# A change to a kernel

A Trainium2 kernel in Tile for eight cores. Each change is traced through the code before it is run; then its result is given, and at the end why.

## The inputs

From the reference program:

~~~python
D_MODEL = 1024
BATCH = 1
SEQ = 2048
DEPTH = 1
DEC_BATCH = 1
DEC_SEQ = 256
PAST_LEN = 128
D_PLE = 256
CHUNK = 64
N_DIR = 2
EPS = 1e-6
GLA_HEADS = 4
GLA_KEY = D_MODEL // 2
GLA_VAL = D_MODEL
GLA_DK = GLA_KEY // GLA_HEADS
GLA_DV = GLA_VAL // GLA_HEADS
GLA_RANK = 16
GLA_TAU = 16.0
SSD_WIDTH = D_MODEL
SSD_HEADDIM = 64
SSD_HEADS = SSD_WIDTH // SSD_HEADDIM
SSD_GROUPS = 4
SSD_HPG = SSD_HEADS // SSD_GROUPS
SSD_STATE = 128
SSD_CONV = 5
SSD_XBC = SSD_WIDTH + 2 * SSD_GROUPS * SSD_STATE
MIX_WIDTH = GLA_VAL + SSD_WIDTH
SPLIT_SIZES = (GLA_KEY, GLA_KEY, GLA_VAL, GLA_VAL, N_DIR * GLA_RANK,
               SSD_WIDTH, SSD_XBC, N_DIR * SSD_HEADS)
IN_WIDTH = (2 * GLA_KEY + 2 * GLA_VAL + N_DIR * GLA_RANK
            + SSD_WIDTH + SSD_XBC + N_DIR * SSD_HEADS)
kernel_name = "hybrid_gla_ssd_parallel_encoder"
_drawn_inputs = setup_float32
def setup_float32(seed: int = 0) -> dict:
    key = jax.random.key(0)
    ks = jax.random.split(key, 24)
    nrm = jax.random.normal
    f32 = jnp.float32
    dt0 = jnp.exp(jax.random.uniform(ks[12], (DEPTH, N_DIR, SSD_HEADS), f32,
                                     float(np.log(1e-3)), float(np.log(1e-1))))
    return {
        "x_prompt": nrm(ks[0], (BATCH, SEQ, D_MODEL), f32),
        "x_sample": nrm(ks[1], (DEC_BATCH, DEC_SEQ, D_MODEL), f32),
        "p_prompt": nrm(ks[2], (DEPTH, BATCH, SEQ, D_PLE), f32),
        "p_sample": nrm(ks[3], (DEPTH, DEC_BATCH, DEC_SEQ, D_PLE), f32),
        "norm_g": 1.0 + 0.02 * nrm(ks[4], (DEPTH, D_MODEL), f32),
        "w_in": nrm(ks[5], (DEPTH, D_MODEL, IN_WIDTH), f32) * D_MODEL ** -0.5,
        "w_gla_gate": nrm(ks[6], (DEPTH, N_DIR, GLA_RANK, GLA_KEY), f32) * GLA_RANK ** -0.5,
        "b_gla_gate": 0.1 * nrm(ks[7], (DEPTH, N_DIR, GLA_KEY), f32),
        "gla_onorm_g": 1.0 + 0.02 * nrm(ks[8], (DEPTH, GLA_DV), f32),
        "conv_w": nrm(ks[9], (DEPTH, SSD_CONV, SSD_XBC), f32) * SSD_CONV ** -0.5,
        "conv_b": 0.02 * nrm(ks[10], (DEPTH, SSD_XBC), f32),
        "dt_bias": dt0 + jnp.log(-jnp.expm1(-dt0)),
        "a_log": jnp.log(jax.random.uniform(ks[11], (DEPTH, N_DIR, SSD_HEADS), f32, 1.0, 16.0)),
        "d_skip": 1.0 + 0.1 * nrm(ks[13], (DEPTH, SSD_HEADS), f32),
        "ssd_norm_g": 1.0 + 0.02 * nrm(ks[14], (DEPTH, SSD_WIDTH), f32),
        "w_out": nrm(ks[15], (DEPTH, MIX_WIDTH, D_MODEL), f32) * MIX_WIDTH ** -0.5,
        "w_ple_gate": nrm(ks[16], (DEPTH, D_MODEL, D_MODEL), f32) * D_MODEL ** -0.5,
        "w_ple_proj": nrm(ks[17], (DEPTH, D_PLE, D_MODEL), f32) * D_PLE ** -0.5,
        "ple_norm_g": 1.0 + 0.02 * nrm(ks[18], (DEPTH, D_MODEL), f32),
        "final_norm_g": 1.0 + 0.02 * nrm(ks[19], (D_MODEL,), f32),
    }
def setup_float32(seed=0):
    import zlib
    import numpy as np
    out = dict(_drawn_inputs(seed))
    spreads = {}
    factors = {'norm_g': 2.942,
     'b_gla_gate': 4.23,
     'gla_onorm_g': 23.759,
     'conv_b': 20.976,
     'ssd_norm_g': 42.888,
     'ple_norm_g': 200.0,
     'final_norm_g': 22.763,
     'd_skip': 63.655}
    for name, (base, spread) in spreads.items():
        noise = np.random.default_rng([zlib.crc32(name.encode()), seed]).standard_normal(out[name].shape)
        drawn = base * np.exp(spread * noise) if base else spread * noise
        out[name] = __import__('jax').numpy.asarray(drawn.astype(out[name].dtype))
    for name, factor in factors.items():
        out[name] = (out[name] * factor).astype(out[name].dtype)
    return out
def setup_inputs():
    return {k: jnp.asarray(v).astype(jnp.bfloat16) for k, v in setup_float32(0).items()}
~~~

## The kernel

This version passes the check below. Parts that the changes do not touch are left out, as marked.

~~~python
import contextlib
import numpy as np
import ml_dtypes
import concourse.bass as bass
from concourse import mybir
from concourse.expressions import smax, smin
BF = mybir.dt.bfloat16
F32 = mybir.dt.float32
AF = mybir.ActivationFunctionType
ALU = mybir.AluOpType
EPS = 1e-6
NT = 288
CH = [(0, 32), (32, 128), (160, 128)]
GROUPS = [list(range(8))]
def input_shard_spec():
    return {}
def _consts():
    i = np.arange(128)
    P, F = i[:, None], i[None, :]
    cols, off, n = [], {}, 0
    def put(name, a):
        nonlocal n
        full = np.zeros((128, a.shape[1]), np.float32)
        full[: a.shape[0]] = a
        off[name] = n
        n += a.shape[1]
        cols.append(full)
# ... lines 28 to 33 left out
    for T in (32, 128):
# ... lines 35 to 44 left out
def _sel():
    t = np.zeros((8, 128, 37), np.float32)
    for r in range(8):
        o = 0 if r == 0 else 2
        for i in range(32):
            t[r, i + o, i] = 1.0
        if r > 0:
            t[r, 0, 32] = t[r, 1, 33] = 1.0
        if r < 7:
            t[r, 34, 34] = t[r, 35, 35] = 1.0
            t[r, :, 36] = 1.0
    return t.astype(ml_dtypes.bfloat16)
def _weave(*streams):
    live = [[g, n] for g, n in streams]
    while live:
        for s in list(live):
            for _ in range(s[1]):
                if next(s[0], "end") == "end":
                    live.remove(s)
                    break
def _mix(main, side, n):
    while next(main, "end") != "end":
        for _ in range(n):
            next(side, None)
def kernel(tc, ins, outs):
# ... lines 70 to 74 left out
    V, S_, G, PE = nc.vector, nc.scalar, nc.gpsimd, nc.tensor
    w_in = ins["w_in"][0].rearrange("(k p) n -> p k n", p=128)
    es = contextlib.ExitStack()
    with es:
        cp = es.enter_context(tc.tile_pool(name="const", bufs=1))
        ap = es.enter_context(tc.tile_pool(name="act", bufs=1))
        pp = es.enter_context(tc.tile_pool(name="ps", bufs=5, space=bass.MemoryType.PSUM))
        tp = es.enter_context(tc.tile_pool(name="tmp", bufs=2))
        wst = es.enter_context(tc.tile_pool(name="wst", bufs=4))
        ss_ = contextlib.ExitStack()
        xp = ss_.enter_context(tc.tile_pool(name="xch", bufs=1))
        stp = ss_.enter_context(tc.tile_pool(name="stp", bufs=4))
        nb = {"pj": 3, "ps": 3, "py": 2}
        turn = [0]
        def bank(tag):
            if tag is None:
                turn[0] += 1
                return "py" if turn[0] % 5 in (1, 3) and turn[0] < 10000 else "ps"
            return tag
        def psum(tag=None):
            tag = bank(tag)
            return pp.tile([128, 512], F32, name="ps", tag=tag, bufs=nb[tag])
        def psum16(tag=None):
            tag = bank(tag)
            return pp.tile([128, 1024], BF, name="psb", tag=tag, bufs=nb[tag])
        x0 = ap.tile([36, 1024], BF, name="x0")
        x1 = ap.tile([128, 1024], BF, name="x1")
        x2 = ap.tile([128, 1024], BF, name="x2")
        pe_t = ap.tile([128, 768], BF, name="pe_t")
# ... lines 104 to 110 left out
        cst = cp.tile([128, ncol], BF, name="cst")
        sel = cp.tile([128, 37], BF, name="sel")
        nc.scalar.dma_start(out=cst[:], in_=cdr[:, :])
        nc.gpsimd.dma_start(out=sel[:], in_=fdr[bass.ds(pid, 1), :, :].rearrange("o p c -> (o p) c"))
        with tc.If(pid < 7) as cmp:
            nc.sync.dma_start(out=x1[:], in_=xpr[bass.ds(mrow, 128), :])
            nc.sync.dma_start(out=x2[:], in_=xpr[bass.ds(mrow + 128, 128), :])
            nc.gpsimd.dma_start(out=ps_[1], in_=ppr[bass.ds(mrow, 128), :])
            nc.gpsimd.dma_start(out=ps_[2], in_=ppr[bass.ds(mrow + 128, 128), :])
        with cmp.Else():
            nc.sync.dma_start(out=x1[:], in_=xsm[0:128, :])
            nc.sync.dma_start(out=x2[:], in_=xsm[128:256, :])
            nc.gpsimd.dma_start(out=ps_[1], in_=psm[0:128, :])
            nc.gpsimd.dma_start(out=ps_[2], in_=psm[128:256, :])
        nc.sync.dma_start(out=x0[0:34, :], in_=xpr[bass.ds(smax(base - 2, 0), 34), :])
        nc.sync.dma_start(out=x0[34:36, :], in_=xpr[bass.ds(smin(base + 288, 2046), 2), :])
        def C(name, rows, w, c0=0):
            return cst[0:rows, co[name] + c0 : co[name] + c0 + w]
        mh = cp.tile([128, 4], F32, name="mh")
        G.memset(mh[:], -0.5)
        prm = cp.tile([128, 256], BF, name="prm")
        V.memset(prm[:], 0.0)
        wg = cp.tile([33, 1024], BF, name="wg")
        V.memset(wg[:], 0.0)
        wsm = cp.tile([128, 8, 64], BF, name="wsm")
        r0 = 0
        for nm, n in (("norm_g", 8), ("gla_onorm_g", 2), ("ssd_norm_g", 8), ("ple_norm_g", 8)):
            nc.gpsimd.dma_start(out=prm[r0 : r0 + n, 128:256], in_=ins[nm][0].rearrange("(t p) -> t p", p=128))
            r0 += n
        nc.sync.dma_start(out=wsm[:, :, 0:32], in_=w_in[:, :, 3072:3104])
        nc.sync.dma_start(out=wsm[:, :, 32:64], in_=w_in[:, :, 6176:6208])
        gw, gb = ins["w_gla_gate"][0], ins["b_gla_gate"][0]
        for d in range(2):
            nc.sync.dma_start(out=wg[d * 16 : d * 16 + 16, d * 512 : d * 512 + 512], in_=gw[d])
        nc.sync.dma_start(out=wg[32:33, :], in_=gb.rearrange("d k -> (d k)").unsqueeze(0))
        dtb = cp.tile([128, 32], BF, name="dtb")
        nc.sync.dma_start(out=dtb[:], in_=ins["dt_bias"][0].rearrange("d h -> (d h)").partition_broadcast(128))
        alg = cp.tile([128, 32], BF, name="alg")
        dsk = cp.tile([2, 8], BF, name="dsk")
        gfin = cp.tile([128, 1024], BF, name="gfin")
        def late_params(first):
            q = [
                nc.gpsimd.dma_start(out=alg[:], in_=ins["a_log"][0].rearrange("d h -> (d h)").partition_broadcast(128)),
                nc.gpsimd.dma_start(out=prm[0:80, 0:128], in_=ins["conv_w"][0].rearrange("k (t p) -> (k t) p", p=128)),
                nc.gpsimd.dma_start(out=prm[80:96, 0:128], in_=ins["conv_b"][0].rearrange("(t p) -> t p", p=128)),
                nc.gpsimd.dma_start(out=ps_[0][0:32, :], in_=ppr[bass.ds(base, 32), :]),
                nc.gpsimd.dma_start(out=gfin[:], in_=ins["final_norm_g"][:].partition_broadcast(128)),
            ]
            with nc.allow_non_contiguous_dma("16 values"):
                q.append(nc.gpsimd.dma_start(out=dsk[:], in_=ins["d_skip"][0].rearrange("(t h) -> h t", h=2)))
            for i in q:
                after(i, first)
        ones = cp.tile([128, 128], BF, name="ones")
        V.memset(ones[:], 1.0)
        flf = cp.tile([128, 1], F32, name="flf")
        flag = flf[:, 0:1]
        def after(a, b):
            tc.add_manual_dep(a.ins, b.ins.name, mybir.DependencyInfo(mybir.DependencyClass.NoSync, mybir.DependencyReason.DATA))
        def wload(col, n=512):
            w = wst.tile([128, 8, 512], BF, name="w", tag="w")
            nc.sync.dma_start(out=w[:, :, 0:n], in_=w_in[:, :, col : col + n])
            return w
        wk = wload(512)
        wv = [wload(1024), wload(1536)]
        uT = ap.tile([128, 8, 292], BF, name="uT", tag="uT")
        uTp = ap.tile([128, 8, 296], BF, name="uTp", tag="s1")
        sq3 = cp.tile([128, 3], F32, name="sq3")
        rms = cp.tile([128, 3], F32, name="rms")
        rlo = cp.tile([128, 3], F32, name="rlo")
        rhb = cp.tile([128, 3], BF, name="rhb")
        V.memset(sq3[:], 1024.0)
        for t in (1, 2, 0):
            n = xs[t].shape[0]
            jk = tp.tile([128, 1024], BF, name="jk", tag="t2k", bufs=6)
            S_.activation(out=jk[0:n, :], in_=xs[t][:], func=AF.Square, accum_out=sq3[0:n, t : t + 1])
        V.tensor_scalar(out=rms[:], in0=sq3[:], scalar1=1.0 / 1024, scalar2=EPS, op0=ALU.mult, op1=ALU.add)
        late_params(G.tensor_tensor(out=rms[:], in0=rms[:], in1=mh[:, 0:3], op=ALU.pow))
        V.tensor_copy(rhb[:], rms[:])
        V.tensor_tensor(out=rlo[:], in0=rms[:], in1=rhb[:], op=ALU.subtract)
        dm = []
        for t in (0, 1, 2):
            n = xs[t].shape[0]
            i_ = sel[0:36, 0:36] if t == 0 else C("id", 128, 128)
            pair = []
            for s in (rms, rlo):
                m_ = tp.tile([128, 128], BF, name="dm", tag="m1", bufs=12)
                V.tensor_scalar(out=m_[0:n, 0:n], in0=i_, scalar1=s[0:n, t : t + 1], scalar2=None, op0=ALU.mult)
                pair.append(m_)
            dm.append(pair)
        V.tensor_copy(flf[:], sel[:, 36:37])
        prT = cp.tile([128, 256], F32, name="prT")
# ... lines 202 to 207 left out
        goT = lambda k: prT[:, 136 + k : 137 + k]
        gsT = lambda k: prT[:, 138 + k : 139 + k]
        gpT = lambda k: prT[:, 146 + k : 147 + k]
        for k in range(8):
# ... lines 212 to 220 left out
            if k % 2 == 0:
                V.tensor_scalar(out=uT[:, k, :], in0=ps[:, 0:292], scalar1=ngT(k), scalar2=None, op0=ALU.mult)
            else:
                S_.activation(out=uT[:, k, :], in_=ps[:, 0:292], func=AF.Copy, scale=ngT(k))
        def rinv(ps, n, name, dep=None):
            r = tp.tile([128, NT], F32, name=name, tag="rinv")
            for i in (
                S_.activation(out=r[:], in_=ps[:, 0:NT], func=AF.Ln, scale=1.0 / n, bias=EPS),
                S_.activation(out=r[:], in_=r[:], func=AF.Exp, scale=-0.5),
            ):
                if dep is not None:
                    after(i, dep)
            return r
        def projT(w, c0, M=128, pad=False):
            ps = psum("pj")
            N = 296 if pad else NT
            for k in range(8):
                rhs = uTp[:, k, :] if pad else uT[:, k, 0:NT]
                PE.matmul(ps[0:M, 0:N], lhsT=w[:, k, c0 : c0 + M], rhs=rhs, start=(k == 0), stop=(k == 7))
            return ps
        lrT = ap.tile([33, NT], BF, name="lrT")
        V.memset(lrT[:], 1.0)
        ps = projT(wsm, 0, M=32)
        V.tensor_copy(lrT[0:32, :], ps[0:32, 0:NT])
        sp = ap.tile([128, 3, 1024], BF, name="sp", tag="s4")
        dt = ap.tile([128, 3, 32], F32, name="dt")
        ab = ap.tile([128, 3, 32], BF, name="ab")
        af = ap.tile([128, 3, 32], F32, name="af")
        Am = cp.tile([128, 32], F32, name="Am")
        spl = []
        for c, (o, T) in enumerate(CH):
            ps = psum()
            for k in range(8):
                PE.matmul(ps[0:T, 0:32], lhsT=uT[:, k, o : o + T], rhs=wsm[:, k, 32:64], start=(k == 0), stop=(k == 7))
            V.tensor_tensor(out=dt[0:T, c, :], in0=ps[0:T, 0:32], in1=dtb[0:T, :], op=ALU.add)
            spl.append(S_.activation(out=dt[0:T, c, :], in_=dt[0:T, c, :], func=AF.Softplus))
            for d in range(2):
                ps = psum()
                PE.matmul(ps[0:T, :], lhsT=lrT[0:33, o : o + T], rhs=wg[0:33, d * 512 : d * 512 + 512], start=True, stop=True)
                spl.append(S_.activation(out=sp[0:T, c, d * 512 : d * 512 + 512], in_=ps[0:T, :], func=AF.Softplus, scale=-1.0))
        ea = S_.activation(out=Am[:], in_=alg[:], func=AF.Exp)
        for i in spl:
            after(ea, i)
        for c, (o, T) in enumerate(CH):
            V.scalar_tensor_tensor(out=af[0:T, c, :], in0=dt[0:T, c, :], scalar=-1.0, in1=Am[0:T, :], op0=ALU.mult, op1=ALU.mult)
            V.tensor_copy(ab[0:T, c, :], af[0:T, c, :])
        for dst, src, n in ((2, 0, 32), (38, 32, 256), (0, 288, 2), (294, 290, 2)):
            V.tensor_copy(uTp[:, :, dst : dst + n], uT[:, :, src : src + n])
        for dst, src in ((34, 32), (36, 30)):
            V.tensor_scalar(out=uTp[:, :, dst : dst + 2], in0=uT[:, :, src : src + 2], scalar1=flag, scalar2=None, op0=ALU.mult)
        qf = ap.tile([128, 2, 4, NT], BF, name="qf", tag="s8")
        kf = ap.tile([128, 2, 4, NT], BF, name="kf", tag="s9")
        ex = ap.tile([128, 2, 4, 9], F32, name="ex")
        v = ap.tile([128, 3, 1024], BF, name="v", tag="v")
        tail = ap.tile([128, 3, 32], F32, name="tail")
        dtt = ap.tile([128, 3, 32], F32, name="dtt")
        Ds = ap.tile([128, 3, 32], F32, name="Ds")
        Ee = [ap.tile([T, 16 * T], BF, name="E%d" % c, tag="E%d" % c) for c, (o, T) in enumerate(CH)]
        def kv_stream():
            for h in range(4):
                ps = projT(wk, h * 128)
                for d in range(2):
                    V.tensor_tensor(out=kf[:, d, h, :], in0=ps[:, 0:NT], in1=kf[:, d, h, :], op=ALU.mult)
                yield
            for j in range(2):
                for c, (o, T) in enumerate(CH):
                    ps = psum("pj")
                    for k in range(8):
                        PE.matmul(ps[0:T, :], lhsT=uT[:, k, o : o + T], rhs=wv[j][:, k, :], start=(k == 0), stop=(k == 7))
                    V.tensor_copy(v[0:T, c, j * 512 : j * 512 + 512], ps[0:T, :])
                    yield
        def gate_stream():
            for h in range(4):
                for d in range(2):
                    nm = "fb"[d]
                    ps = psum()
                    for c, (o, T) in enumerate(CH):
                        l = sp[0:T, c, d * 512 + h * 128 : d * 512 + h * 128 + 128]
                        PE.matmul(ps[:, o : o + T], lhsT=l, rhs=C("c%s%d" % (nm, T), T, T), start=True, stop=True)
                        PE.matmul(ps[:, NT + 3 * c : NT + 3 * c + 3], lhsT=l, rhs=C("x%s%d" % (nm, T), T, 3), start=True, stop=True)
                    after(S_.activation(out=kf[:, d, h, :], in_=ps[:, 0:NT], func=AF.Exp, scale=-1.0), ea)
                    S_.activation(out=qf[:, d, h, :], in_=ps[:, 0:NT], func=AF.Exp)
                    S_.activation(out=ex[:, d, h, :], in_=ps[:, NT : NT + 9], func=AF.Exp)
                yield
            V.tensor_scalar(out=ex[:, 0, :, 1:3], in0=ex[:, 0, :, 1:3], scalar1=flag, scalar2=None, op0=ALU.mult)
            V.tensor_scalar(out=ex[:, 1, :, 4:6], in0=ex[:, 1, :, 4:6], scalar1=flag, scalar2=None, op0=ALU.mult)
        def decay_stream():
            for c, (o, T) in enumerate(CH):
                ps = psum()
                PE.matmul(ps[0:T, 0:16], lhsT=C("gt", T, T), rhs=ab[0:T, c, 0:16], start=True, stop=True)
                PE.matmul(ps[0:T, 16:32], lhsT=C("lt", T, T), rhs=ab[0:T, c, 16:32], start=True, stop=True)
                PE.matmul(ps[:, 32:64], lhsT=ones[0:T, :], rhs=ab[0:T, c, :], start=True, stop=True)
                S_.activation(out=tail[0:T, c, :], in_=ps[0:T, 0:32], func=AF.Exp)
                S_.activation(out=Ds[:, c, :], in_=ps[:, 32:64], func=AF.Exp)
            for q, m_ in ((tail, 32), (Ds, 128)):
                V.tensor_scalar(out=q[0:m_, 0, 0:16], in0=q[0:m_, 0, 0:16], scalar1=flf[0:m_, 0:1], scalar2=None, op0=ALU.mult)
                V.tensor_scalar(out=q[:, 1, 16:32], in0=q[:, 1, 16:32], scalar1=flag, scalar2=None, op0=ALU.mult)
            for c, (o, T) in enumerate(CH):
                V.tensor_tensor(out=dtt[0:T, c, :], in0=tail[0:T, c, :], in1=dt[0:T, c, :], op=ALU.mult)
            yield
            for g in range(4):
                for c, (o, T) in enumerate(CH):
                    pe_ = psum()
                    for hh in range(4):
                        h = g * 4 + hh
                        la = tp.tile([128, 128], BF, name="la", tag="m1", bufs=12)
                        lb = tp.tile([128, 128], BF, name="lb", tag="m1", bufs=12)
# ... lines 328 to 331 left out
                        PE.matmul(oc, lhsT=lb[0:T, 0:T], rhs=C("ge", T, T), start=False, stop=True)
                    S_.activation(out=Ee[c][:, g * 4 * T : (g + 1) * 4 * T], in_=pe_[0:T, 0 : 4 * T], func=AF.Exp)
                    yield
        _weave((gate_stream(), 1), (kv_stream(), 1), (decay_stream(), 1))
        ed = [ap.tile([128, 8, NT], BF, name="ed0"), ap.tile([128, 8, NT], BF, name="ed1", tag="s4")]
        for d in range(2):
            abx = []
            for c, (o, T) in enumerate(CH):
                a_ = tp.tile([128, 1024], BF, name="abx", tag="t2k", bufs=6)
                G.tensor_copy(a_[0:T, :].rearrange("p (h e) -> p h e", e=64), ab[0:T, c, d * 16 : d * 16 + 16].unsqueeze(2).to_broadcast([T, 16, 64]))
                abx.append(a_)
            for t in range(8):
                ps = psum()
                for c, (o, T) in enumerate(CH):
                    PE.matmul(ps[:, o : o + T], lhsT=abx[c][0:T, t * 128 : t * 128 + 128], rhs=C("le" if d == 0 else "ge", T, T), start=True, stop=True)
                S_.activation(out=ed[d][:, t, :], in_=ps[:, 0:NT], func=AF.Exp)
        de = ap.tile([128, 4, 8], F32, name="de")
        V.tensor_scalar(out=de[:, 0, :], in0=ed[0][:, :, 31], scalar1=flag, scalar2=None, op0=ALU.mult)
        V.tensor_tensor(out=de[:, 1, :], in0=ed[0][:, :, 159], in1=de[:, 0, :], op=ALU.mult)
        V.tensor_copy(de[:, 2, :], ed[1][:, :, 160])
        V.scalar_tensor_tensor(out=de[:, 3, :], in0=ed[1][:, :, 32], scalar=flag, in1=de[:, 2, :], op0=ALU.mult, op1=ALU.mult)
# ... lines 353 to 357 left out
        dT = cp.tile([128, 8], F32, name="dT")
        V.tensor_copy(dT[:], pd[:, 0:8])
        xcT = ap.tile([128, 8, NT], BF, name="xcT")
        BT = ap.tile([128, 4, NT], BF, name="BT")
        CT = ap.tile([128, 4, NT], BF, name="CT")
        sbG = xp.tile([128, 8, 264], BF, name="sbG", tag="sndG")
        sbS = xp.tile([128, 8, 264], BF, name="sbS", tag="sndS")
        dcy = ap.tile([128, 8, 6], F32, name="dcy")
        cg = ap.tile([128, 4, 4], F32, name="cg")
        cs = ap.tile([128, 4, 16], F32, name="cs")
        tt = V.tensor_tensor
        def stt(out, in0, sc, in1, e=V):
            e.scalar_tensor_tensor(out=out, in0=in0, scalar=sc, in1=in1, op0=ALU.mult, op1=ALU.add)
        v2 = lambda a: a.rearrange("p (a b) -> p a b", a=2)
        def state(nm):
            return stp.tile([128, 2, 1024], BF, name=nm, tag=nm, bufs=1)
        def conv_stream():
            for gi in range(4):
                w = wload(4128 + gi * 512)
                for j in range(4):
                    t = gi * 4 + j
                    dg = tp.tile([128, 5, 128], BF, name="dg", tag="dg", bufs=2)
# ... lines 380 to 383 left out
                    xr = tp.tile([128, 296], BF, name="xr", tag="h5", bufs=6)
                    S_.copy(out=xr[:], in_=ps[:, 0:296])
                    ps2 = psum("pj")
                    for k in range(5):
                        PE.matmul(ps2[:, 0:292], lhsT=dg[:, k, :], rhs=xr[:, k : k + 292], start=(k == 0), stop=(k == 4))
                    dst = xcT[:, t, :] if t < 8 else (BT[:, t - 8, :] if t < 12 else CT[:, t - 12, :])
                    S_.activation(out=dst[:, 0:32], in_=ps2[:, 0:32], func=AF.Silu, bias=cbT(t))
                    S_.activation(out=dst[:, 32:288], in_=ps2[:, 36:292], func=AF.Silu, bias=cbT(t))
                    yield
        St = [state("S%d" % c) for c in range(3)]
        VWg = St[1]
        Dg = lambda c, d, h: ex[:, d, h, 3 * c + 2 : 3 * c + 3]
        def gla_state_stream():
            for c, (o, T) in enumerate(CH):
                kn = tp.tile([128, 1024], BF, name="kn", tag="t2k", bufs=6)
# ... lines 399 to 403 left out
                V.tensor_copy(kn[0:T, :], pt[0:T, :])
                yield
                for h in range(4):
                    ps = psum()
# ... lines 408 to 410 left out
                    for d in range(2):
                        sc = ex[:, d, h, 3 * c + 1 : 3 * c + 2]
                        o_, i_ = St[c][:, d, h * 256 : h * 256 + 256], ps[:, d * 256 : d * 256 + 256]
                        if d == 0 or h % 2:
                            S_.activation(out=o_, in_=i_, func=AF.Copy, scale=sc)
                        else:
                            V.tensor_scalar(out=o_, in0=i_, scalar1=sc, scalar2=None, op0=ALU.mult)
                    if h % 2:
                        yield
            for h in range(4):
                hc = slice(h * 256, h * 256 + 256)
# ... lines 422 to 424 left out
                stt(sbG[:, 2 * h : 2 * h + 2, 128:256], v2(VWg[:, 1, hc]), Dg(0, 1, h), v2(St[0][:, 1, hc]))
            yield
            dgx = lambda c, d: ex[:, d, :, 3 * c + 2]
            tt(out=cg[:, 0, :], in0=dgx(0, 0), in1=dgx(1, 0), op=ALU.mult)
            tt(out=cg[:, 1, :], in0=cg[:, 0, :], in1=dgx(2, 0), op=ALU.mult)
            tt(out=cg[:, 2, :], in0=dgx(1, 1), in1=dgx(2, 1), op=ALU.mult)
            tt(out=cg[:, 3, :], in0=cg[:, 2, :], in1=dgx(0, 1), op=ALU.mult)
            V.memset(sbG[:, :, 256:264], 0.0)
            for i, q in ((0, 1), (1, 3)):
                V.tensor_copy(dcy[:, :, i].rearrange("p (h t) -> p h t", t=2), cg[:, q, :].unsqueeze(2).to_broadcast([128, 4, 2]))
            V.tensor_copy(sbG[:, :, 256:258], dcy[:, :, 0:2])
            tt(out=sbG[:, :, 258:260], in0=dcy[:, :, 0:2], in1=sbG[:, :, 256:258], op=ALU.subtract)
            yield
        _weave((conv_stream(), 1), (gla_state_stream(), 1))
        def a2a(dst, src):
            with tc.collective(replica_groups=GROUPS, shared_outs=[dst[:]], sems=1) as cc:
                (recv,) = cc.sems
                inc = cc.remote_dma_broadcast_einops(dst[:], src[:], remote_sem=recv, rearrange="R p S f -> S p R f")
                cc.wait_inc(recv, inc, acquire=[dst[:]])
        rbG = xp.tile([128, 8, 264], BF, name="rbG", tag="rcvG")
        a2a(rbG, sbG)
        xf = ap.tile([128, 3, 1024], BF, name="xf", tag="s5")
        xb = ap.tile([128, 3, 1024], BF, name="xb", tag="s6")
        Bn = ap.tile([128, 3, 512], BF, name="Bn", tag="s7")
        H = [state("H%d" % c) for c in range(3)]
        VWs = H[1]
        def b64(a):
            return a.unsqueeze(2).to_broadcast([a.shape[0], a.shape[1], 64])
        def h64(a):
            return a.rearrange("p (h e) -> p h e", e=64)
        s8 = lambda a: a.rearrange("p (s f) -> p s f", s=8)
        def sscale(out, in0, dec, in1, e):
            t = tp.tile([128, 1024], BF, name="sst", tag="t2k", bufs=6)
            e.tensor_tensor(out=h64(t[:]), in0=h64(in0), in1=b64(dec), op=ALU.mult)
            if len(out.shape) == 3:
                e.tensor_tensor(out=out, in0=s8(t[:]), in1=s8(in1), op=ALU.add)
            else:
                e.tensor_tensor(out=out, in0=t[:], in1=in1, op=ALU.add)
        def ssd_state_stream():
            for c, (o, T) in enumerate(CH):
# ... lines 465 to 467 left out
                xn = tp.tile([128, 1024], BF, name="xn", tag="t2k", bufs=6)
                S_.copy(out=xn[0:T, :], in_=pt[0:T, :])
                xt = [tp.tile([128, 1024], BF, name="xt%d" % d, tag="t2k", bufs=6) for d in range(2)]
                tt(out=h64(xt[0][0:T, :]), in0=h64(pt[0:T, :]), in1=b64(dtt[0:T, c, 0:16]), op=ALU.mult)
                G.tensor_tensor(out=h64(xt[1][0:T, :]), in0=h64(xn[0:T, :]), in1=b64(dtt[0:T, c, 16:32]), op=ALU.mult)
                for d, xd in ((0, xf), (1, xb)):
                    G.tensor_tensor(out=h64(xd[0:T, c, :]), in0=h64(xn[0:T, :]), in1=b64(dt[0:T, c, d * 16 : d * 16 + 16]), op=ALU.mult)
                yield
                pt = psum16()
                for g in range(4):
                    PE.transpose(pt[0:T, g * 128 : g * 128 + 128], BT[:, g, o : o + T], C("id", 128, 128))
                S_.copy(out=Bn[0:T, c, :], in_=pt[0:T, 0:512])
                yield
                for g in range(4):
                    ps = psum()
# ... lines 483 to 502 left out
        zg = ap.tile([128, 8, NT], BF, name="zg", tag="s2")
        zs = ap.tile([128, 8, NT], BF, name="zs", tag="s3")
        def q_stream():
            w = wload(0)
            for h in range(4):
                ps = projT(w, h * 128)
                for d in range(2):
                    V.scalar_tensor_tensor(out=qf[:, d, h, :], in0=ps[:, 0:NT], scalar=128.0 ** -0.5, in1=qf[:, d, h, :], op0=ALU.mult, op1=ALU.mult)
                yield
        silus = []
        def z_stream():
            for j, (col, zt) in enumerate(((2048, zg), (2560, zg), (3104, zs), (3616, zs))):
                w = wload(col)
                for i in range(4):
                    ps = projT(w, i * 128)
                    silus.append(S_.activation(out=zt[:, (j % 2) * 4 + i, :], in_=ps[:, 0:NT], func=AF.Silu))
                    yield
        def glaG():
            rbf = ap.tile([128, 8, 2], F32, name="rbfG")
            tt(out=rbf[:], in0=rbG[:, :, 256:258], in1=rbG[:, :, 258:260], op=ALU.add)
            ob = xp.tile([128, 8, 256], BF, name="obG", tag="sndG")
            V.memset(ob[:, 0, 0:128], 0.0)
            V.memset(ob[:, 7, 128:256], 0.0)
            for st in range(7):
                for r, q, a, i in ((st, st + 1, 0, 0), (7 - st, 6 - st, 128, 1)):
                    stt(ob[:, q, a : a + 128], ob[:, r, a : a + 128], rbf[:, r, i : i + 1], rbG[:, r, a : a + 128])
            rb2 = xp.tile([128, 8, 256], BF, name="rb2G", tag="rcvG")
            a2a(rb2, ob)
            return rb2
# ... lines 532 to 534 left out
        rbS = xp.tile([128, 8, 264], BF, name="rbS", tag="rcvS")
        a2a(rbS, sbS)
        yi = xcT
        dD = ap.tile([128, 8, 128], BF, name="dD", tag="s1")
        for t in range(8):
            S_.activation(out=dD[:, t, :], in_=C("id", 128, 128), func=AF.Copy, scale=dT[:, t : t + 1])
        def ssd_local_stream():
            for g in range(4):
# ... lines 543 to 545 left out
                for c, (o, T) in enumerate(CH):
                    ps = psum()
                    PE.matmul(ps[0:T, 0:T], lhsT=BT[:, g, o : o + T], rhs=CT[:, g, o : o + T], start=True, stop=True)
                    cbf = tp.tile([128, 128], BF, name="cbf", tag="m1", bufs=12)
                    cbb = tp.tile([128, 128], BF, name="cbb", tag="m1", bufs=12)
                    tt(out=cbf[0:T, 0:T], in0=ps[0:T, 0:T], in1=C("le", T, T), op=ALU.mult)
                    tt(out=cbb[0:T, 0:T], in0=ps[0:T, 0:T], in1=C("gt", T, T), op=ALU.mult)
                    Tm = []
                    r4 = lambda a: a.rearrange("p (h i) -> p h i", h=4)
                    for d, cbx in ((0, cbf), (1, cbb)):
                        t_ = tp.tile([128, 512], BF, name="T%d" % d, tag="T%d" % d)
                        V.tensor_tensor(out=r4(t_[0:T, 0 : 4 * T]), in0=r4(Ee[c][:, g * 4 * T : (g + 1) * 4 * T]), in1=cbx[0:T, 0:T].unsqueeze(1).to_broadcast([T, 4, T]), op=ALU.mult)
                        Tm.append(t_)
                    for hh in range(4):
                        h = g * 4 + hh
                        dst = py[hh // 2][(hh % 2) * 64 : (hh % 2) * 64 + 64, o : o + T]
                        for d, xd in ((0, xf), (1, xb)):
                            PE.matmul(dst, lhsT=xd[0:T, c, h * 64 : h * 64 + 64], rhs=Tm[d][0:T, hh * T : hh * T + T], start=False, stop=False)
                    yield
                for j in range(2):
                    t = 2 * g + j
# ... lines 567 to 569 left out
                    for (pq, Hx, c) in ((ps, H[0][:, 0, tc_], 1), (ps, VWs[:, 0, tc_], 2), (pr, VWs[:, 1, tc_], 0), (pr, H[2][:, 1, tc_], 1)):
                        o, T = CH[c]
                        PE.matmul(pq[:, o : o + T], lhsT=Hx, rhs=CT[:, g, o : o + T], start=True, stop=True)
                    for pq, d, a, b in ((ps, 0, 32, 288), (pr, 1, 0, 160)):
                        t_ = tp.tile([128, NT], BF, name="zt", tag="h5", bufs=6)
                        tt(out=t_[:, a:b], in0=pq[:, a:b], in1=ed[d][:, t, a:b], op=ALU.mult)
                        PE.matmul(py[j][:, a:b], lhsT=C("id", 128, 128), rhs=t_[:, a:b], start=False, stop=(d == 1))
                    S_.copy(out=yi[:, t, :], in_=py[j][:, 0:NT])
                    for d, c, i in ((0, 1, 0), (0, 2, 1), (1, 1, 2), (1, 0, 3)):
                        o, T = CH[c]
                        if d == 0:
                            S_.activation(out=ed[d][:, t, o : o + T], in_=ed[d][:, t, o : o + T], func=AF.Copy, scale=de[:, i, t : t + 1])
                        else:
                            G.tensor_scalar(out=ed[d][:, t, o : o + T], in0=ed[d][:, t, o : o + T], scalar1=de[:, i, t : t + 1], scalar2=None, op0=ALU.mult)
                    yield
        at = ap.tile([128, 3, 512], BF, name="at", tag="s7")
        def gla_att_stream():
            for c, (o, T) in enumerate(CH):
                pa, pb = psum(), psum()
                for h in range(4):
# ... lines 590 to 598 left out
                for d in range(2):
                    for h in range(4):
                        V.tensor_scalar(out=qf[:, d, h, o : o + T], in0=qf[:, d, h, o : o + T], scalar1=ex[:, d, h, 3 * c : 3 * c + 1], scalar2=None, op0=ALU.mult)
                yield
        def ssdG():
            rbf = ap.tile([128, 8, 4], F32, name="rbfS")
            tt(out=rbf[:], in0=rbS[:, :, 256:260], in1=rbS[:, :, 260:264], op=ALU.add)
            ob = xp.tile([128, 8, 256], BF, name="obS", tag="sndS")
            V.memset(ob[:, 0, 0:128], 0.0)
            V.memset(ob[:, 7, 128:256], 0.0)
            for st in range(7):
# ... lines 610 to 613 left out
                t_ = tp.tile([128, 128], BF, name="pm", tag="pm")
                G.tensor_tensor(out=h64(t_[:]), in0=h64(ob[:, r, 128:256]), in1=b64(rbf[:, r, 2:4]), op=ALU.mult)
                G.tensor_tensor(out=ob[:, q, 128:256], in0=t_[:], in1=rbS[:, r, 128:256], op=ALU.add)
            rb2 = xp.tile([128, 8, 256], BF, name="rb2S", tag="rcvS")
            a2a(rb2, ob)
            return rb2
        def gla_entry(h):
            hc = slice(h * 256, h * 256 + 256)
            Pf, Pb = rb2G[:, 2 * h : 2 * h + 2, 0:128], rb2G[:, 2 * h : 2 * h + 2, 128:256]
            stt(v2(St[0][:, 0, hc]), Pf, Dg(0, 0, h), v2(St[0][:, 0, hc]))
            stt(v2(VWg[:, 0, hc]), Pf, cg[:, 0, h : h + 1], v2(VWg[:, 0, hc]))
            stt(v2(VWg[:, 1, hc]), Pb, cg[:, 2, h : h + 1], v2(VWg[:, 1, hc]))
            stt(v2(St[2][:, 1, hc]), Pb, Dg(2, 1, h), v2(St[2][:, 1, hc]))
        def gla_out_stream():
            gla_entry(0)
            for h in range(4):
                if h < 3:
                    gla_entry(h + 1)
                po = [psum(), psum()]
                pn = psum("pj")
                for b in range(2):
                    vc = slice(h * 256 + b * 128, h * 256 + b * 128 + 128)
                    Pf, Pb = rb2G[:, 2 * h + b, 0:128], rb2G[:, 2 * h + b, 128:256]
                    Sf = [Pf, St[0][:, 0, vc], VWg[:, 0, vc]]
                    Sb = [VWg[:, 1, vc], St[2][:, 1, vc], Pb]
                    for c, (o, T) in enumerate(CH):
                        dst = po[b][:, o : o + T]
                        PE.matmul(dst, lhsT=v[0:T, c, vc], rhs=at[0:T, c, h * T : h * T + T], start=True, stop=False)
                        PE.matmul(dst, lhsT=Sf[c], rhs=qf[:, 0, h, o : o + T], start=False, stop=False)
                        PE.matmul(dst, lhsT=Sb[c], rhs=qf[:, 1, h, o : o + T], start=False, stop=True)
                    sq = tp.tile([128, NT], BF, name="sq", tag="h5", bufs=6)
                    S_.activation(out=sq[:], in_=po[b][:, 0:NT], func=AF.Square)
                    PE.matmul(pn[:, 0:NT], lhsT=ones[:], rhs=sq[:], start=(b == 0), stop=(b == 1))
                rr = rinv(pn, 256, "ro", lnexp)
                for b in range(2):
                    t_ = tp.tile([128, NT], BF, name="ot", tag="h5", bufs=6)
                    V.scalar_tensor_tensor(out=t_[:], in0=po[b][:, 0:NT], scalar=goT(b), in1=rr[:], op0=ALU.mult, op1=ALU.mult)
                    tt(out=zg[:, 2 * h + b, :], in0=t_[:], in1=zg[:, 2 * h + b, :], op=ALU.mult)
                yield
        def ple_stream():
            wpp = wst.tile([128, 2, 1024], BF, name="wpp", tag="w")
            nc.sync.dma_start(out=wpp[:], in_=ins["w_ple_proj"][0].rearrange("(k p) n -> p k n", p=128))
            pT = tp.tile([128, 1024], BF, name="pT", tag="t2k", bufs=6)
            pt = psum16("pj")
            for k in range(2):
                for c, (o, T) in enumerate(CH):
                    PE.transpose(pt[:, k * NT + o : k * NT + o + T], ps_[c][0:T, k * 128 : k * 128 + 128], C("id", T, T))
            V.tensor_copy(pT[:, 0 : 2 * NT], pt[:, 0 : 2 * NT])
            yield
            pnn = psum()
            for m in range(8):
                ps = psum("pj")
                for k in range(2):
                    PE.matmul(ps[:, 0:NT], lhsT=wpp[:, k, m * 128 : m * 128 + 128], rhs=pT[:, k * NT : k * NT + NT], start=(k == 0), stop=(k == 1))
                S_.activation(out=en[:, m, :], in_=ps[:, 0:NT], func=AF.Copy, scale=gpT(m))
                sq = tp.tile([128, NT], BF, name="sq", tag="h5", bufs=6)
                S_.activation(out=sq[:], in_=ps[:, 0:NT], func=AF.Square)
                PE.matmul(pnn[:, 0:NT], lhsT=ones[:], rhs=sq[:], start=(m == 0), stop=(m == 7))
                if m % 4 == 3:
                    yield
            rr = rinv(pnn, 1024, "re", lnexp)
            for m in range(8):
                G.tensor_tensor(out=en[:, m, :], in0=en[:, m, :], in1=rr[:], op=ALU.mult)
            yield
        wov = ins["w_out"][0].rearrange("(k p) n -> p k n", p=128)
        wgv = ins["w_ple_gate"][0].rearrange("(k p) n -> p k n", p=128)
        wo = []
        hp = ap.tile([128, 8, NT], F32, name="hp", tag="s5")
        def wo_load():
            for m in range(4):
                w = wst.tile([128, 16, 256], BF, name="wo", tag="w")
                nc.sync.dma_start(out=w[:], in_=wov[:, :, m * 256 : m * 256 + 256])
                wo.append(w)
        def o_stream():
            for m in range(8):
                mc = slice(m * 128, m * 128 + 128)
                oc = slice((m % 2) * 128, (m % 2) * 128 + 128)
                ps = psum("pj")
                for k in range(8):
                    PE.matmul(ps[:, 0:NT], lhsT=wo[m // 2][:, k, oc], rhs=zg[:, k, :], start=(k == 0), stop=False)
                for c, (o, T) in enumerate(CH):
                    n = xs[c].shape[0]
                    rs = sel[0:36, 0:32] if c == 0 else C("id", 128, 128)
                    PE.matmul(ps[:, o : o + T], lhsT=xs[c][0:n, mc], rhs=rs, start=False, stop=(c == 2))
                S_.copy(out=hp[:, m, :], in_=ps[:, 0:NT])
                yield
        turn[0] = 10000
        en = ap.tile([128, 8, NT], BF, name="en")
        loc = ssd_local_stream()
        att = gla_att_stream()
        with tc.high_priority(4000):
            rb2S = ssdG()
        _weave((zst, 1), (loc, 1))
        lnexp = S_.preload_act_table_set("natural_log_exp_and_others")
        for i in silus:
            after(lnexp, i)
        wpl = ple_stream()
        next(wpl)
        wo_load()
        next(att)
        next(att)
        _weave((att, 1), (wpl, 1), (gla_out_stream(), 1))
        def ssd_out_stream():
            pn = psum("py")
            for t in range(8):
                g = t // 2
                for d in range(2):
                    ps = psum("ps")
                    PE.matmul(ps[:, 0:NT], lhsT=rb2S[:, t, d * 128 : d * 128 + 128], rhs=CT[:, g, :], start=True, stop=True)
                    t_ = tp.tile([128, NT], BF, name="zt", tag="h5", bufs=6)
                    tt(out=t_[:], in0=ps[:, 0:NT], in1=ed[d][:, t, :], op=ALU.mult)
                    tt(out=yi[:, t, :], in0=t_[:], in1=yi[:, t, :], op=ALU.add)
                tt(out=yi[:, t, :], in0=yi[:, t, :], in1=zs[:, t, :], op=ALU.mult)
                sq = tp.tile([128, NT], BF, name="sq", tag="h5", bufs=6)
                S_.activation(out=sq[:], in_=yi[:, t, :], func=AF.Square)
                PE.matmul(pn[:, 0:NT], lhsT=ones[:], rhs=sq[:], start=(t == 0), stop=(t == 7))
                yield
            rr = rinv(pn, 1024, "ry", lnexp)
            for t in range(8):
                V.scalar_tensor_tensor(out=zs[:, t, :], in0=yi[:, t, :], scalar=gsT(t), in1=rr[:], op0=ALU.mult, op1=ALU.mult)
            yield
        ost = o_stream()
        for i, _ in enumerate(ssd_out_stream()):
            if i not in (1, 4, 7):
                next(ost)
        for _ in ost:
            pass
        turn[0] = 0
        ss_.close()
        outp = es.enter_context(tc.tile_pool(name="outp", bufs=1))
        wpg = []
        for m in range(2):
            w = ap.tile([128, 8, 512], BF, name="wpg0", tag="s6") if m == 0 else outp.tile([128, 8, 512], BF, name="wpg1")
            nc.sync.dma_start(out=w[:], in_=wgv[:, :, m * 512 : m * 512 + 512])
            wpg.append(w)
        hT = ap.tile([128, 8, NT], BF, name="hT", tag="uT")
        hf = ap.tile([128, 8, NT], BF, name="hf", tag="s9")
        my = ap.tile([128, 3, 1024], BF, name="my", tag="v")
        o0, o1 = outs[0][0], outs[1][0]
        al2, al1 = [outp.tile([128, 8, 1024], BF, name="al%d" % i) for i in range(2)]
        for c, r0, T, al in ((2, 0, 64, al2), (2, 64, 64, al2), (1, 0, 128, al1), (0, 0, 32, al2)):
            o = CH[c][0] + r0
            oc_ = slice(o, o + T)
            pr_ = slice(r0, r0 + T)
            for m in range(8):
                mc = slice(m * 128, m * 128 + 128)
                oc = slice((m % 2) * 128, (m % 2) * 128 + 128)
                ps = psum("pj")
                for k in range(8, 16):
                    PE.matmul(ps[:, 0:T], lhsT=wo[m // 2][:, k, oc], rhs=zs[:, k - 8, oc_], start=(k == 8), stop=(k == 15))
                tt(out=hT[:, m, oc_], in0=ps[:, 0:T], in1=hp[:, m, oc_], op=ALU.add)
            pt = psum16()
            for m in range(8):
                oc = slice((m % 4) * 128, (m % 4) * 128 + 128)
                ps = psum("pj")
                for k in range(8):
                    PE.matmul(ps[:, 0:T], lhsT=wpg[m // 4][:, k, oc], rhs=hT[:, k, oc_], start=(k == 0), stop=(k == 7))
                sg = tp.tile([128, NT], BF, name="sg", tag="h5", bufs=6)
                S_.activation(out=sg[:, 0:T], in_=ps[:, 0:T], func=AF.Sigmoid)
                tt(out=sg[:, 0:T], in0=sg[:, 0:T], in1=en[:, m, oc_], op=ALU.mult)
                tt(out=hf[:, m, oc_], in0=sg[:, 0:T], in1=hT[:, m, oc_], op=ALU.add)
                PE.transpose(pt[pr_, m * 128 : m * 128 + 128], hf[:, m, oc_], C("id", 128, 128))
            jk = tp.tile([128, 1024], BF, name="jk", tag="t2k", bufs=6)
            sf = tp.tile([128, 2], F32, name="sf", tag="sf")
            S_.activation(out=jk[pr_, :], in_=pt[pr_, :], func=AF.Square, accum_out=sf[pr_, 0:1])
            V.tensor_scalar(out=sf[pr_, 1:2], in0=sf[pr_, 0:1], scalar1=1.0 / 1024, scalar2=EPS, op0=ALU.mult, op1=ALU.add)
            G.tensor_tensor(out=sf[pr_, 0:1], in0=sf[pr_, 1:2], in1=mh[pr_, 0:1], op=ALU.pow)
            V.scalar_tensor_tensor(out=my[pr_, c, :], in0=pt[pr_, :], scalar=sf[pr_, 0:1], in1=gfin[pr_, :], op0=ALU.mult, op1=ALU.mult)
            with tc.collective(replica_groups=GROUPS, shared_outs=[al[pr_]], sems=1) as cc:
                (recv,) = cc.sems
                inc = cc.remote_dma_broadcast_einops(al[pr_], my[pr_, c, :], remote_sem=recv, repeat="R p f -> S p R f")
                cc.wait_inc(recv, inc, acquire=[al[pr_]])
            a = r0 + (0 if c == 0 else 32 + (c - 1) * 128)
            rows = o0[0:2016, :].rearrange("(r i) f -> i r f", i=288)[a : a + T]
            nc.sync.dma_start(out=rows[:, 0:4, :], in_=al[pr_, 0:4, :])
            nc.scalar.dma_start(out=rows[:, 4:7, :], in_=al[pr_, 4:7, :])
            last = o0[2016:2048, :] if c == 0 else o1[(c - 1) * 128 + r0 : (c - 1) * 128 + r0 + T, :]
            nc.scalar.dma_start(out=last, in_=al[pr_, 7, :])
~~~

## The check

Each version is built for the chip and then run in the instruction-level simulator with its race detector on. The run must end, and the outputs must be finite and agree with the reference within bounds. A version can fail by a data race, a semaphore race, a deadlock, NaN or inf, wrong values, a read of memory that it has not written, or a refusal by the build. The simulator fills memory that was never written with NaN and refuses most reads of bytes that still belong to an earlier tile. Tile gives a tile its slot at its first write; tiles of one tag take their slots in the order in which the code first writes them, while other ready work may be reordered; a deadlock over slots is found when the kernel is built. The race detector takes semaphore waits and drains, with what follows from them, as order. Queue order serves between TensorE's matmuls and transposes, except in the row-tile case below; on another engine it does not order a compute instruction's write after an earlier compute instruction's read, whatever the distance. It also counts as data races, when nothing orders them, two engines on one PSUM bank and 32-partition quadrant, reads included; two matmuls from different row tiles of one tiling mode into one bank and quadrant; and two Pool instructions in which different Q7 cores both read or both write the same 16 partitions, the cores being counted from each operand's start partition. A wait on an engine's compute instruction covers its earlier compute instructions. Most reads of SBUF or PSUM bytes last written under another tensor's name are refused, padding included.

## Change 1, to the kernel above

~~~diff
--- before.py
+++ after.py
@@ -275,7 +275,8 @@
         tail = ap.tile([128, 3, 32], F32, name="tail")
         dtt = ap.tile([128, 3, 32], F32, name="dtt")
         Ds = ap.tile([128, 3, 32], F32, name="Ds")
-        Ee = [ap.tile([T, 16 * T], BF, name="E%d" % c, tag="E%d" % c) for c, (o, T) in enumerate(CH)]
+        e12 = ap.tile([128, 4096], BF, name="e12", tag="e12")
+        Ee = [ap.tile([32, 512], BF, name="E0"), e12[:, 0:2048], e12[:, 2048:4096]]
         def kv_stream():
             for h in range(4):
                 ps = projT(wk, h * 128)
@@ -725,13 +726,17 @@
                     tt(out=yi[:, t, :], in0=t_[:], in1=yi[:, t, :], op=ALU.add)
                 tt(out=yi[:, t, :], in0=yi[:, t, :], in1=zs[:, t, :], op=ALU.mult)
                 sq = tp.tile([128, NT], BF, name="sq", tag="h5", bufs=6)
+                S_.activation(out=zs[:, t, :], in_=yi[:, t, :], func=AF.Copy, scale=gsT(t))
                 S_.activation(out=sq[:], in_=yi[:, t, :], func=AF.Square)
-                PE.matmul(pn[:, 0:NT], lhsT=ones[:], rhs=sq[:], start=(t == 0), stop=(t == 7))
-                yield
-            rr = rinv(pn, 1024, "ry", lnexp)
-            for t in range(8):
-                V.scalar_tensor_tensor(out=zs[:, t, :], in0=yi[:, t, :], scalar=gsT(t), in1=rr[:], op0=ALU.mult, op1=ALU.mult)
-            yield
+                last.append(PE.matmul(pn[:, 0:NT], lhsT=ones[:], rhs=sq[:], start=(t == 0), stop=(t == 7)))
+                yield
+            last.append(rinv(pn, 1024, "ry", lnexp))
+        wpg = []
+        for m in range(2):
+            w = ap.tile([128, 8, 512], BF, name="wpg%d" % m, tag=("s6", "e12")[m])
+            nc.sync.dma_start(out=w[:], in_=wgv[:, :, m * 512 : m * 512 + 512])
+            wpg.append(w)
+        last = []
         ost = o_stream()
         for i, _ in enumerate(ssd_out_stream()):
             if i not in (1, 4, 7):
@@ -741,11 +746,7 @@
         turn[0] = 0
         ss_.close()
         outp = es.enter_context(tc.tile_pool(name="outp", bufs=1))
-        wpg = []
-        for m in range(2):
-            w = ap.tile([128, 8, 512], BF, name="wpg0", tag="s6") if m == 0 else outp.tile([128, 8, 512], BF, name="wpg1")
-            nc.sync.dma_start(out=w[:], in_=wgv[:, :, m * 512 : m * 512 + 512])
-            wpg.append(w)
+        rry = last[-1]
         hT = ap.tile([128, 8, NT], BF, name="hT", tag="uT")
         hf = ap.tile([128, 8, NT], BF, name="hf", tag="s9")
         my = ap.tile([128, 3, 1024], BF, name="my", tag="v")
@@ -761,7 +762,9 @@
                 ps = psum("pj")
                 for k in range(8, 16):
                     PE.matmul(ps[:, 0:T], lhsT=wo[m // 2][:, k, oc], rhs=zs[:, k - 8, oc_], start=(k == 8), stop=(k == 15))
-                tt(out=hT[:, m, oc_], in0=ps[:, 0:T], in1=hp[:, m, oc_], op=ALU.add)
+                yr = tp.tile([128, 144], F32, name="yr", tag="h5", bufs=6)
+                tt(out=yr[:, 0:T], in0=ps[:, 0:T], in1=rry[:, oc_], op=ALU.mult)
+                G.tensor_tensor(out=hT[:, m, oc_], in0=yr[:, 0:T], in1=hp[:, m, oc_], op=ALU.add)
             pt = psum16()
             for m in range(8):
                 oc = slice((m % 4) * 128, (m % 4) * 128 + 128)
@@ -786,6 +789,6 @@
             a = r0 + (0 if c == 0 else 32 + (c - 1) * 128)
             rows = o0[0:2016, :].rearrange("(r i) f -> i r f", i=288)[a : a + T]
             nc.sync.dma_start(out=rows[:, 0:4, :], in_=al[pr_, 0:4, :])
-            nc.scalar.dma_start(out=rows[:, 4:7, :], in_=al[pr_, 4:7, :])
-            last = o0[2016:2048, :] if c == 0 else o1[(c - 1) * 128 + r0 : (c - 1) * 128 + r0 + T, :]
-            nc.scalar.dma_start(out=last, in_=al[pr_, 7, :])
+            nc.sync.dma_start(out=rows[:, 4:7, :], in_=al[pr_, 4:7, :])
+            end = o0[2016:2048, :] if c == 0 else o1[(c - 1) * 128 + r0 : (c - 1) * 128 + r0 + T, :]
+            nc.sync.dma_start(out=end, in_=al[pr_, 7, :])
~~~

### Trace

1. Hunks in order.
 - `Ee`: tags E1 and E2 become one tile `e12` [128,4096] BF; `E0` loses its explicit tag.
 - `ssd_out_stream`: ScalarE writes `zs` = `yi`·`gsT(t)`. The final VectorE normalising loop and its yield go. The `rinv` tile is kept in `last`.
 - `wpg`: both loads move before `ost`, into tags s6 and e12.
 - Tail: `outp` loses wpg1, and `rry = last[-1]`.
 - Per-chunk loop: a new F32 tile `yr` (tag h5), a VectorE multiply by `rry`, and a GpSimd add into `hT`.
 - Stores: the scalar-queue stores move to sync, and the variable `last` is renamed `end`.

2. `Ee`. E1 and E2 took 16·128·2 = 4096 bytes each, and `e12` takes 8192, so the sum is unchanged. For T=128, g=3, the slice is 1536:2048 inside each half. `Ee[0]` is [32,512], and T=32 uses 4·32 columns per g. `ed0` is likewise made inside a list with only a name. `e12` is written by the Exp in `decay_stream` and read by the `T%d` products at the same offsets.

3. `wpg`. The s6 slot already had to hold 8·512·2 = 8192 bytes, and wpg1 fits e12 exactly. Could the load overwrite live data? `xb` and `Ee` are last read in `ssd_local_stream`, which `_weave((zst, 1), (loc, 1))` exhausts earlier in the trace, so Tile makes the loads wait for those releases. In the code they follow the `wo` loads. wo[3] needs the slot of an earlier "w" tile, and `ple_stream` frees that without using `wpg`. No cycle appears.

4. Generator and `last`. `last = []` runs before the first `next`, and the closure reads it late. The stream now yields 8 times. `next(ost)` runs for i = 0,2,3,5,6, and `for _ in ost` drains the remaining three. After the eighth yield the enumerate loop resumes the generator, which appends the `rinv` result and stops. So `last[-1]` is the [128,288] F32 tile. The later store variable is `end`, so nothing rebinds `last`.

5. `zs`. `yi` = y·zs is complete before the new activation overwrites `zs[:, t, :]`. Tile tracks that write after read, and the Square then reads `yi` as before. `gsT` is a [128,1] F32 column, and the same scale form serves `ngT`. Does moving rr change the value? The all-ones matmul makes rr equal on all partitions for each token. Column j of the w_out product is linear in `zs[:, :, j]`, so multiplying by `rry[:, oc_]` afterwards gives the same sum, with similar bf16 relative rounding.

6. `yr`. 144·4 = 576 bytes is under the 592 of `xr` in the same tag, and T is at most 128. The multiply has one PSUM input, F32, and an SBUF F32 operand. The GpSimd add reads `yr` and `hp`, both in SBUF, and writes `hT`, also SBUF. The ban on GpSimd touching PSUM is respected. `rry` is the last user of tag rinv, so no later tile takes its slot.

7. h5 order. Each chunk writes yr 0..7 and then sg 0..7, over six slots. yr(m=6) waits for hT(m=0), and sg(0) waits for hT(m=2). All of these drain before the gate matmuls need hT, so no cycle forms.

8. Stores. All three now sit on sync behind the acquire of `al`. Completion is tracked by Tile. The reuse of `al2` rows 0:32 by c=0 conflicts with the first chunk's stores, and those are tracked reads.

9. New GpSimd neighbours. The old tail had only the `pow` as a compute instruction on this engine. Partitions by chunk: (2,0) uses 0–63, (2,64) uses `sf[64:128]` and `mh[64:128]`, (1,0) uses 0–127. Cores are counted from the operand start, so the (2,64) pow has core 0 on 64–79, up to core 3 on 112–127. The new add runs on all 128 partitions from 0, so core 4 reads and writes 64–79. Different cores read, and write, the same 16-partition groups, which the check counts as a race when unordered.

10. Are they ordered? The adds of chunk (2,64) precede its pow through real waits: hT → gate matmul → `hf` → transpose → Square → `tensor_scalar` → pow. The adds of the next chunk (1,0) do not feed that pow. Their inputs are `zs`, `wo`, `rry` and `hp`, ready long before. While the pow waits for the [64,1024] Square and the `tensor_scalar`, TensorE can run the eight matmuls for m=0 of chunk (1,0), VectorE writes yr, and the add is ready.

11. If add(1,m=0) is queued first, the pow waits for its data only on VectorE's `tensor_scalar`, which carries no wait on that add. The first VectorE wait on the new adds comes at yr(m=6), through the h5 slot. If the pow goes first, the add waits on yr, and a yr placed behind the `my` operation, which waits for the pow, carries the order. Some of m=0..5 probably lie outside it. Queue order does not help: the Trainium skill's GPSIMD page says consecutive Pool instructions are no barrier between Q7 cores.

12. Does the old tail avoid this? The chunk (1,0) pow follows a long chain, with its `tensor_scalar` behind the previous `my` operation on VectorE in the expected schedule, hence after the (2,64) pow. That protection does not cover the new adds.

13. Bytes differ between the pow (`sf`, `mh`) and the adds (`yr`, `hp`, `hT`). The rule is worded by partitions, reads against reads included, so disjoint bytes need not save it. That reading, and the exact schedule, are the remaining doubts. The partly omitted bodies do not touch this tail.

14. Values, space, slots and names close. The one fault found is the partition-64 pow against the unordered full-width adds of chunk (1,0), likely but schedule-dependent. The forecast is a data race on GpSimd.

Verdict before the run: it fails with a data race (chance of passing: 39 in 100).

### Result

The version passed the check.

## Why change 1 passed

A near version was refused by the build:

~~~text
ValueError: Not enough space for pool "stp" with 24 kb per partition, max_allocated=0 in MemoryType.SB. There was 23.0625 kb per partition left
Pool allocated at kernel.py:102
~~~

From that version to this one:

~~~diff
--- before.py
+++ after.py
@@ -763,5 +763,5 @@
                 for k in range(8, 16):
                     PE.matmul(ps[:, 0:T], lhsT=wo[m // 2][:, k, oc], rhs=zs[:, k - 8, oc_], start=(k == 8), stop=(k == 15))
-                yr = tp.tile([128, 128], F32, name="yr", tag="yr", bufs=3)
+                yr = tp.tile([128, 144], F32, name="yr", tag="h5", bufs=6)
                 tt(out=yr[:, 0:T], in0=ps[:, 0:T], in1=rry[:, oc_], op=ALU.mult)
                 G.tensor_tensor(out=hT[:, m, oc_], in0=yr[:, 0:T], in1=hp[:, m, oc_], op=ALU.add)
~~~

The tightest place shown is SBUF space. `yr = tp.tile([128, 144], F32, name="yr", tag="h5", bufs=6)` needs 144·4 = 576 bytes. `xr`, `[128, 296]` BF under the same tag, already takes 592, so the six slots do not grow.

The near version gave `yr` its own tag: 128·4·3 = 1536 bytes, 1.5 KiB more in `tp`. Pool `stp` then wanted its six `state` tiles of 4096 bytes, the 24 kb of the message, and 23.0625 kb were left. Returning 1.5 KiB makes 24.5625 by this arithmetic; no message prints that figure. The rule comes from the code and the Tile language: tiles of one tag share slots sized to the largest.

`e12` holds the 8192 bytes of the old E1 and E2, and `xb` and `Ee` are last read before the `wpg` loads. Only `gsT(t)` enters `zs`; the per-token factor commutes with the sum over k, so `rry[:, oc_]` afterwards is sound.

For the Pool pair the run reported nothing. An order through `my` is possible: `my` needs the pow, and a `yr` behind `my` on VectorE passes that order to its add. The schedule is not printed.

The trace in hindsight. Steps 10 and 11 rested on guesses about the schedule: "the add is ready" and "Some of m=0..5 probably lie outside it". They assumed that VectorE would run `yr` of chunk (1,0) ahead of `my` of chunk (2,64). The code writes `my` first. Step 12 relied on VectorE's "expected schedule" to protect the later pow and denied the same order to the adds.

Tag order narrows the gap: a first `ps` of chunk (1,0) comes after all eight gate tiles of tag pj, and its `yr` after all eight `sg`. This does not prove an order against the pow; step 14's "likely" was unsupported. Step 9's core map is right, and the passing version holds that pair. The detector's silence shows an order in this build only; on a chip the pair is not run.

Step 6's 576 against 592 was the space check that mattered, and it was right.

To carry over. When a late temporary is added where SBUF is nearly full, compare its bytes with the largest tile of the tag it joins; a tag of its own costs all its slots. A Pool hazard argued from a guessed schedule supports a risk, not yet the forecast.
